# A change to a kernel

A Trainium2 kernel in raw Bass. Each change is traced through the code before it is run; then its result is given, and at the end why.

## The inputs

From the reference program:

~~~python
D_MODEL = 1024
BATCH = 1
SEQ = 512
DEPTH = 1
CHUNK = 64
N_LEFT_CHUNKS = 8
BAND = (N_LEFT_CHUNKS + 1) * CHUNK
D_MIX = D_MODEL
D_ATTN = D_MIX // 2
HEAD_DIM = 64
N_HEADS = D_ATTN // HEAD_DIM
D_POOL = D_MIX - D_ATTN
POOL_WINDOWS = (2, 4, 8, 16)
N_POOL_GROUPS = len(POOL_WINDOWS)
POOL_GROUP_DIM = D_POOL // N_POOL_GROUPS
REL_CLIP = 128
N_REL = 2 * REL_CLIP + 1
D_FF = 2816
D_IN = 3 * D_ATTN + D_POOL
EPS = 1e-6
NEG_INF = -1e30
N_DIFF_HEADS = 4
DIFF_HEAD_DIM = 64
DIFF_V_DIM = 2 * DIFF_HEAD_DIM
DIFF_WIDTH = N_DIFF_HEADS * DIFF_V_DIM
N_MLSTM_HEADS = 4
MLSTM_QK_DIM = 64
MLSTM_V_DIM = 128
MLSTM_WIDTH = N_MLSTM_HEADS * MLSTM_V_DIM
MIX_WIDTH = DIFF_WIDTH + MLSTM_WIDTH
CONV_WIDTH = 4
Q_BLOCK = 128
D_FF_2 = 4 * D_MODEL
ROPE_THETA = 10000.0
IN_WIDTH = sum(IN_SIZES)
IN_OFFSETS = tuple(int(o) for o in np.cumsum(IN_SIZES)[:-1])
CONV_CH = 2 * N_MLSTM_HEADS * MLSTM_QK_DIM
_drawn_inputs = setup_inputs
def setup_inputs(seed=0):
    out = dict(first_inputs(seed))
    for name, value in second_inputs(seed + 1).items():
        if name != "x":
            out[name + "_2"] = value
    return out
def setup_inputs(seed=0):
    import zlib
    import numpy as np
    out = dict(_drawn_inputs(seed))
    spreads = {}
    factors = {'q_norm': 4.405, 'k_norm': 4.821, 'conv_b_2': 8.0, 'b_igate_2': 8.0, 'lambda_k2_2': 6.17}
    for name, (base, spread) in spreads.items():
        noise = np.random.default_rng([zlib.crc32(name.encode()), seed]).standard_normal(out[name].shape)
        drawn = base * np.exp(spread * noise) if base else spread * noise
        out[name] = __import__('jax').numpy.asarray(drawn.astype(out[name].dtype))
    for name, factor in factors.items():
        out[name] = (out[name] * factor).astype(out[name].dtype)
    return out
~~~

## The kernel

This version passes the check below. Parts that the changes do not touch are left out, as marked.

~~~python
from contextlib import ExitStack
import numpy as np
import concourse.bass as bass
from concourse import mybir
ALU = mybir.AluOpType
ACT = mybir.ActivationFunctionType
F32 = mybir.dt.float32
F32R = mybir.dt.float32r
P = 128
S = 512
TT = S // P
D = 1024
DT = D // P
EPS = 1e-6
BIG = 1e30
N_REL, REL_ROW = 257, 384
FF = 2816
FF2 = 4096
HALF = 16
# ... lines 20 to 67 left out
FT = FF // P
# ... lines 69 to 83 left out
GEN, _ = numbered([("f1", 8), ("m1", 8), ("f2", 8), ("m2", 8), ("f3", 32)])
X_NEW, _ = numbered([("input", 8), ("f2", 8), ("post", 4)])
X_ORDER = (0, 1, 6, 7, 3, 2, 4, 5)
X_TURNED, _ = numbered([("input", 8), ("m2", 8)])
TOKEN_SQ, _ = numbered([("input", 4), ("mix", 8), ("x", 4), ("out", 8)])
TOKEN_STD, _ = numbered([("mix", 4), ("out", 4)])
F3_ORDER = (0, 4, 1, 5, 2, 6, 3, 7)
SQ, _ = numbered([("m1", 8), ("f2", 8), ("m2", 16)])
SPREAD, _ = numbered([("f1", 1), ("m1", 1), ("f2", 1), ("m2", 1)])
NORM = {n: i for i, n in enumerate(["m1", "f2", "m2"])}
GAINS = ["ffn1_norm", "mix_norm", "ffn2_norm", "final_norm", "norm_mix_pre_2", "norm_mlp_pre_2"]
def build(nc, t):
    with ExitStack() as ctx:
# ... lines 97 to 268 left out
        bank = [ctx.enter_context(nc.psum_tensor(f"bank{i}", [P, S], F32)) for i in range(8)]
# ... lines 270 to 278 left out
        x_new, xt_hi, xt_lo = sem("x_new"), sem("xt_hi"), sem("xt_lo")
# ... lines 280 to 282 left out
        z_ready, s_ready, t_ready, hid_hi, hid_done = sem("z_ready"), sem("s_ready"), sem("t_ready"), sem("hid_hi"), sem("hid_done")
# ... lines 284 to 333 left out
        def sp_up(sp, name, mats, ht0, tiles):
# ... lines 335 to 353 left out
            with sp.Fori(first, tiles // per) as it:
# ... lines 355 to 364 left out
        def sp_cols(sp, name, m, tiles, col0):
            for j in range(tiles):
# ... lines 367 to 483 left out
        def _(act):
# ... lines 485 to 548 left out
            def up(name, dst, gated, head=None):
                per = 2 if gated else 4
                tiles = FT - HALF if (gated and name.endswith("1")) else HALF
                def turn(it):
                    for j in range(per):
# ... lines 554 to 567 left out
                        else:
                            nxt(j)
                            act.wait_ge(acc_free, val(RES[name] + j + 1))
                            if c >= 2:
                                act.wait_ge(hid_done, val(c - 1))
# ... lines 573 to 579 left out
                with act.Fori(0 if head is None else 1, tiles // per) as it:
# ... lines 581 to 630 left out
            def bias_load(h):
                if h >= 4:
                    act.wait_ge(a_biased, 2 * TT * (h // 2 - 1))
                for row0, width in ((0, 192), (64, 256)):
                    at = REL_ROW * h + P - 1 - row0
                    first = rel_rep_dram[row0:row0 + 1, at:at + 1].copy()
# ... lines 637 to 831 left out
                act.wait_ge(acc_free, RES["mv"] + k + 1)
                act.copy(mv_plain[:, k, :, 0:P], mv_raw[:, k, :].rearrange("p (h c) -> p h c", h=MH)).then_inc(mv_ready, 1)
            act.wait_ge(x_spilled, 16 * TT)
            for w in range(4 * DH + 8):
                if w in (0, 2, 4, 6, 8):
                    split_hi(BLK["mqk"] + w // 2 + AHEAD)
                if w in (11, 13, 15, 19):
                    value_raw((11, 13, 15, 19).index(w))
                if w < 4 * DH:
                    d_expo(2 * w)
                    d_expo(2 * w + 1)
                if w == 9:
                    split_hi(BLK["mv"] + 3)
                if 2 <= w < 4 * DH + 2:
                    d_keep_turned(w - 2)
                if 10 <= w < 14:
                    act.wait_ge(c_sum, w - 9)
                    act.activation(mqk_raw[:, w - 10, :], c_acc[:, w - 10, :], ACT.Tanh, scale=0.5).then_inc(c_tanh, 1)
                if w == 20:
                    act.wait_ge(g_cols, 1)
                    act.activation(floor_col[:], comb_col, ACT.Exp, scale=-1.0).then_inc(m_floor, 1)
                    split_hi(BLK["mo"])
                if w == 21:
                    split_hi(BLK["mo"] + 1)
                if w == 22:
                    m_expo(0)
                if w >= 11 and (w - 11) % TT == 0:
                    d_square((w - 11) // TT)
            value_copy(0)
            value_copy(1)
            def m_squares(h, half):
                act.wait_ge(m_ncp, 2 * h + half + 1)
                for j in (2 * half, 2 * half + 1):
                    i = TT * h + j
                    if i >= 8:
                        act.wait_ge(m_nsq, i - 7)
                    act.activation(m_sqs[:, i % 8, :], m_num[:, h, half, j % 2 * MV:j % 2 * MV + P], ACT.Square, scale=float(P) ** -0.5,
                                   accum_out=m_ss[:, i:i + 1]).then_inc(m_nsq, 1)
            def gate_tanh(i):
                act.wait_ge(acc_free, RES["mo"] + i + 1)
                act.activation(gate_o[:, i, :], gate_o[:, i, :], ACT.Tanh, scale=0.5).then_inc(mo_tanh, 1)
            def d_normed_hi(h):
                act.wait_ge(e_full, h + 1)
                act.copy(part[1][:, 4 + h, :], d_full[:, h % 2, :]).then_inc(e_hi, 1)
            for u in range(MH * TT + 5):
                if u + 1 < MH * TT:
                    m_expo(u + 1)
                if u < 2:
                    value_copy(u + 2)
                if u == 4:
                    act.wait_ge(e_rturned, 1)
                    act.copy(rstd_rows[0:DH, :], bank[2][0:DH, :]).then_inc(e_rows_hi, 1)
                if u in (2, 6, 9, 12, 15):
                    split_hi(BLK["mo"] + 2 + (2, 6, 9, 12, 15).index(u))
                if u in (7, 9, 11, 13):
                    d_normed_hi(u // 2 - 3)
                if u in (5, 9, 13, 17):
                    gate_tanh(u // 4 - 1)
                if u >= 5 and u % 2 == 1 and (u - 5) // 2 < 2 * MH:
                    m_squares(*divmod((u - 5) // 2, 2))
            act.wait_ge(m_var, 1)
            act.activation(m_dn[:], m_dn[:], ACT.Sqrt).then_inc(m_std, 1)
            for h in range(MH):
                act.wait_ge(m_norm, h + 1)
                act.activation(part[0][:, h, :], m_full[:, h % 2, :], ACT.Identity, scale=mlstm_gain[:, h:h + 1]).then_inc(m_hi, 1)
                if h == 1:
                    split_hi(BLK["out2"] + 1 + AHEAD)
            for t_ in range(TT):
                act.dma_start(x_rows[:, t_, :], x_spill[:, t_, :]).then_inc(x_returned[t_], 16)
            def mix_square(c, t_):
                act.wait_ge(acc_ready, RES["out2"] + TT * c + t_ + 1)
                if c or t_ >= 2:
                    act.wait_ge(token_sq, TOKEN_SQ["mix"] + TT * c + t_ - 1)
                act.activation(sq[:, t_ % 2, :], out2_bank(c, t_)[:], ACT.Square, scale=float(D) ** -0.5,
                               accum_out=mix_ss[:, c, t_:t_ + 1]).then_inc(token_sq, 1)
            def mix_deviation(t_):
                act.wait_ge(token_sq, TOKEN_SQ["mix"] + TT + t_ + 1)
                act.wait_ge(q_ready, 1)
                act.activation(mix_std[:, t_:t_ + 1], mix_ss[:, 1, t_:t_ + 1], ACT.Sqrt, bias=mix_ss[:, 0, t_:t_ + 1]).then_inc(token_std, 1)
            def mix_hi(t_):
# ... lines 912 to 919 stand in the diff
                act.wait_ge(x_new, X_NEW["post"] + t_ + 1)
                act.wait_ge(token_sq, TOKEN_SQ["x"] + t_)
                act.activation(square_row, x_rows[:, t_, :], ACT.Square, scale=float(D) ** -0.5,
                               accum_out=pre_ss[:, t_:t_ + 1]).then_inc(token_sq, 1)
            for j in range(3):
                split_hi(BLK["out2"] + 4 + j)
            for t_ in range(TT):
                mix_square(0, t_)
            split_hi(BLK["out2"] + 7)
            for t_ in range(2):
                mix_square(1, t_)
                mix_deviation(t_)
            split_hi(BLK["f3_up0"])
            for t_ in range(2):
                mix_hi(t_)
                mix_square(1, 2 + t_)
                mix_deviation(2 + t_)
            split_hi(BLK["f3_up0"] + 1)
            for t_ in range(2, TT):
                mix_hi(t_)
            def x_square_at(j):
                if j < TT:
                    x_square(j)
            def f3_splits(name, c, extra=None):
                for j in range(8):
                    split_hi(BLK[name] + 8 * c + j + AHEAD)
                    if extra is not None:
                        extra(j)
            up("f3_up0", part[0], False, lambda: None)
            for c in range(2):
                f3_splits("f3_dn0", c, x_square_at if c == 0 else None)
            up("f3_up1", part[0], False)
            def out_square(c, t_):
                act.wait_ge(o_sum, TT * c + t_ + 1)
                act.wait_ge(token_sq, TOKEN_SQ["out"] + max(TT * c + t_ - 1, 0))
                act.activation(sq[:, t_ % 2, :], f3_half(t_, c), ACT.Square, scale=float(D) ** -0.5,
                               accum_out=out_ss[:, c, t_:t_ + 1]).then_inc(token_sq, 1)
            f3_splits("f3_dn1", 0)
            for j in range(2):
                split_hi(BLK["f3_dn1"] + 8 + j + AHEAD)
            for t_ in range(TT):
                out_square(0, t_)
            for j in range(2, 6):
                split_hi(BLK["f3_dn1"] + 8 + j + AHEAD)
            act.wait_ge(q_ready, 3)
            for t_ in range(TT):
                out_square(1, t_)
                act.wait_ge(token_sq, TOKEN_SQ["out"] + TT + t_ + 1)
                act.activation(out_std[:, t_:t_ + 1], out_ss[:, 1, t_:t_ + 1], ACT.Sqrt, scale=pre_q[:, 1, t_:t_ + 1],
                               bias=out_ss[:, 0, t_:t_ + 1]).then_inc(token_std, 1)
        @block.vector
        def _(dve):
            chained = [0]
            def link(ins):
                chained[0] += 1
                ins.then_inc(v1, 1)
                dve.wait_ge(v1, chained[0])
            def split_lo(b, it=None, step=0):
                if it is None:
                    if b >= NBLK:
                        return
                    dve.wait_ge(w_hi, b + 1)
                else:
                    dve.wait_ge(w_hi, it * step + (b + 1))
                beside = it is None and b == BLK["gate"]
                for n, piece in enumerate(block_parts(b, it)):
                    low = gate_low(n) if beside else piece(w_low[b % RING])
                    last = dve.tensor_tensor(low, piece(w_raw[b % RING]), piece(w_high[b % RING]).bitcast(F32), ALU.subtract)
                last.then_inc(w_lo, 1)
            def result(r):
                dve.wait_ge(acc_ready, r + 1)
                return bank[r % BANKS]
            def residual_lo(gen, n, g, dst):
                dve.wait_ge(xt_hi, GEN[gen] + n + 1)
                dve.scalar_tensor_tensor(dst[:, 8 + n, :], x[:, n, :], gains[:, g, n:n + 1], dst[:, n, :].bitcast(F32),
                                         ALU.mult, ALU.subtract).then_inc(xt_lo, 1)
            def norm(name):
                dve.wait_ge(std_ready, SPREAD[name] + 1)
                if SPREAD[name] > 0:
                    dve.wait_ge(bc_ready, SPREAD[name])
# ... lines 1000 to 1003 left out
            def up(name, dst, gated, head=None):
                per = 2 if gated else 4
                tiles = FT - HALF if (gated and name.endswith("1")) else HALF
                def turn(it):
                    for j in range(per):
# ... lines 1009 to 1035 left out
                        dve.tensor_tensor(low_of(dst, place, idx, it), ff_t[:, j % 2, :], place.bitcast(F32), ALU.subtract).then_inc(hid_done, 1)
# ... lines 1037 to 1040 left out
                with dve.Fori(0 if head is None else 1, tiles // per) as it:
# ... lines 1042 to 1060 left out
            for n in range(DT):
                dve.wait_ge(xt_hi, GEN["f1"] + n + 1)
                dve.scalar_tensor_tensor(part[0][:, 8 + n, :], x_bank(n)[:], gains[:, 0, n:n + 1], part[0][:, n, :].bitcast(F32),
                                         ALU.mult, ALU.subtract).then_inc(xt_lo, 1)
# ... lines 1065 to 1496 left out
            def mix_lo(t_):
                for i, n in enumerate(F3_ORDER):
                    dve.wait_ge(xt_hi, GEN["f3"] + DT * t_ + i + 1)
                    dve.scalar_tensor_tensor(f3_in(n)[1][:, t_ * P:(t_ + 1) * P], turn_bank(t_, n),
                                             gains[:, 5, n:n + 1], f3_in(n)[0][:, t_ * P:(t_ + 1) * P].bitcast(F32),
                                             ALU.mult, ALU.subtract).then_inc(xt_lo, 1)
# ... lines 1503 to 1632 left out
            pool.tensor_tensor(head_rstd[:, 0:TT * DH], head_std[:, 0:TT * DH], exponents, ALU.pow).then_inc(e_rec, 1)
        @block.tensor
        def _(pe):
            def parts(region, k):
                return part[region][:, k, :], part[region][:, 8 + k, :]
            def finish(mm):
                mm.then_inc(acc_ready, 1)
            def norm_stat(name, sums=1):
                pe.wait_ge(sq_added, SQ[name] + DT * sums)
                for s_ in range(sums):
                    for i in range(TT):
                        mm = pe.matmul(bank[4][:, s_ * TT + i:s_ * TT + i + 1], sq_sum[:, s_, i * P:(i + 1) * P],
                                       const[:, C_ONES:C_ONES + 1], start=True, stop=True)
                mm.then_inc(stat_ready, 1)
            def norm_spread(name):
                n = SPREAD[name]
                col = TT if name == "m2" else 0
                pe.wait_ge(recip_ready, n + 1)
                if n > 0:
                    pe.wait_ge(rstd_ready, n)
                else:
                    pe.wait_ge(x_new, X_NEW["input"] + X_ORDER.index(3) + 1)
                for i in range(TT):
                    mm = pe.matmul(bank[5][:, i * P:(i + 1) * P], r_col[:, col + i:col + i + 1].broadcast_to([P, P]), CI(C_IDENT),
                                   start=True, stop=True)
                mm.then_inc(bc_ready, 1)
            def tile(b, r, src, k0=0, nk=8, skip=0, start=True, stop=True, need=None, m=P, order=None):
                hi, lo = w_tiles(b)
                for at, k in enumerate(order or range(nk)):
                    if need is not None:
                        need(k0 + k)
                    x_hi, x_lo = src(k0 + k)
                    mm = split3(pe, bank[r % BANKS][0:m, :], hi[:, skip + k, 0:m], lo[:, skip + k, 0:m], x_hi, x_lo,
                                start and at == 0, stop and at == nk - 1, at == 0)
                return mm
            def side_by_side(name, tiles, k, src, need=None, very_first=False):
                if need is not None:
                    need(k)
                x_hi, x_lo = src(k)
                for j in range(tiles):
                    b, r = BLK[name] + j, RES[name] + j
                    if k == 0:
                        block_ready(pe, b)
                        free_bank(pe, r)
                    hi, lo = w_tiles(b)
                    new = (j == 0 and not very_first) if k == 0 else (k == DT - 1 and j > 0)
                    mm = split3(pe, bank[r % BANKS][:], hi[:, k, :], lo[:, k, :], x_hi, x_lo, k == 0, k == DT - 1, new)
                    if k == DT - 1:
                        finish(mm)
            def up(name, src, gated, gen=None, after=(), done=0):
                tiles = 2 * (FT - HALF if name.endswith("1") else HALF) if gated else HALF
                def turn(it):
                    side = done if it is None else 0
                    if it is None and gated:
                        side = 1
                        for k in range(DT):
                            side_by_side(name, side, k, src, lambda k: pe.wait_ge(xt_lo, GEN[gen] + k + 1), BLK[name] == 0)
                        after[0]()
                    for q in range(side, RING):
                        b, r = BLK[name] + q, RES[name] + q
                        block_ready(pe, b, it, RING)
                        free_bank(pe, r, it, RING)
                        if it is None and BLK[name] == 0 and q >= 2:
                            pe.wait_ge(x_new, X_NEW["input"] + (X_ORDER.index(6) + 1 if q == 2 else DT))
                        need = None
                        if it is None and q == (2 if BLK[name] == 0 else side):
                            need = (lambda k: after[1]() if k == 4 else None) if gated else gen
                        finish(tile(b, r, src, need=need, order=None if gated else F3_ORDER))
                if gen is not None:
                    turn(None)
                with pe.Fori(0 if gen is None else 1, tiles // RING) as it:
                    turn(it)
            def down(name, blocks, hid, h0, tiles):
                def turn(it):
                    for j in range(BANKS):
                        r = RES[name] + j
                        free_bank(pe, r, it, BANKS)
                        for c in range(blocks):
                            b = BLK[name] + j * blocks + c
                            block_ready(pe, b, it, BANKS * blocks)
# ... lines 1713 to 1720 stand in the diff
                with pe.Fori(0, DT // BANKS) as it:
                    turn(it)
            def columns(name, n, src, after=None, need=None, first=0, within=None, order=None):
                for i in range(first, n):
                    block_ready(pe, BLK[name] + i)
                    free_bank(pe, RES[name] + i)
                    finish(tile(BLK[name] + i, RES[name] + i, src, need=need if i == 0 else within if i == 1 else None, order=order))
                    if after is not None:
                        after(i)
            def values(name, region, after=None):
                for j in range(4):
                    b = BLK[name] + j
                    block_ready(pe, b)
                    hi, lo = w_tiles(b, S)
                    for kk in range(2):
                        k = 2 * j + kk
                        x_hi, x_lo = parts(region, k)
                        for i in range(TT):
                            if k == 0:
                                free_bank(pe, RES[name] + i)
                            mm = split3(pe, bank[(RES[name] + i) % BANKS][:], x_hi[:, i * P:(i + 1) * P], x_lo[:, i * P:(i + 1) * P],
                                        hi[:, kk, :], lo[:, kk, :], k == 0, k == DT - 1, kk == 0 and i == 0)
                            if k == DT - 1:
                                finish(mm)
                        if after is not None:
                            after(k)
            def keep_busy(n, out):
                for _ in range(n):
                    pe.transpose(out[:, 0:P], CI(C_IDENT), CI(C_IDENT))
            pe.wait_ge(ident_in, 16)
            keep_busy(10, bank[1])
            for n in range(DT):
                if n == 2:
                    keep_busy(14, bank[1])
                if n % 2 == 0:
                    pe.wait_ge(x_in[n // 2], 16)
                if n >= 6:
                    pe.wait_ge(x_new, X_NEW["input"] + n - 5)
                for i in range(TT):
                    mm = pe.transpose(x_bank(n)[:, i * P:(i + 1) * P], x_tok[:, i, n * P:(n + 1) * P], CI(C_IDENT))
                mm.then_inc(x_turned, 1)
            def lam_sum():
                pe.wait_ge(lam_made, 1)
                pe.matmul(bank[5][:, 0:2], const[0:64, C_ONES:C_ONES + P], lam_pr[0:64, :], start=True, stop=True).then_inc(lam_summed, 1)
            def norm_steps(name):
                return (lambda: norm_stat(name) if name != "f1" else None, lambda: norm_spread(name))
            def ffn(f, region, hid):
                src = lambda k: parts(region, k)
                up(f"f{f}_up0", src, True, f"f{f}", norm_steps(f"f{f}"))
                down(f"f{f}_dn0", 2, hid, HID[f"f{f}_up0"], HALF)
                up(f"f{f}_up1", src, True)
                down(f"f{f}_dn1", 1, hid, HID[f"f{f}_up1"], FT - HALF)
            ffn(1, 0, 1)
            def head_stat(i):
                pe.wait_ge(y_lo, i + 1)
                pe.wait_ge(pads_zero, 2)
                to_rows = head_sums_at[:, P - 2 * i:2 * P - 2 * i]
                pe.matmul(bank[4][:], to_rows, part[2][:, 4 + i % 2, :], start=i == 0, stop=False)
                pe.matmul(bank[4][:], to_rows, part[2][:, 6 + i % 2, :], start=False, stop=i == 7).then_inc(h_stat, 1)
            def turn_rstd(dst, n, ready, done):
                pe.wait_ge(ready, 1)
                for t_ in range(TT):
                    mm = pe.transpose(dst[0:n, t_ * P:(t_ + 1) * P], head_rstd[:, n * t_:n * (t_ + 1)], CI(C_IDENT))
                mm.then_inc(done, 1)
            def after_qk(i):
                if i == 0:
                    norm_stat("m1")
                if i >= 3:
                    head_stat(i - 3)
            lam_sum()
            x_in1 = lambda k: parts(0, k)
            columns("qk", 8, x_in1, after_qk, need=lambda k: pe.wait_ge(xt_lo, GEN["m1"] + k + 1),
                    within=lambda k: norm_spread("m1") if k == 4 else None)
            def after_v(k):
                for i in ((5,), (6, 7), (), (), (), (), (), ())[k]:
                    head_stat(i)
                if k == 3:
                    pe.wait_ge(h_rows_lo, 1)
                for i in ((), (), (), (0, 1), (2, 3), (4, 5), (6, 7), ())[k]:
                    head_spread(i)
# ... lines 1801 to 1873 left out
            def a_spread_sums(p):
# ... lines 1875 to 1877 left out
                for q in range(TT):
                    for c in range(2):
                        at = 8 * p + TT * c + q
                        mm = pe.matmul(bank[2][64 * c:64 * (c + 1), q * P:(q + 1) * P], a_rec[:, at:at + 1].broadcast_to([P, 64]),
# ... lines 1882 to 1937 left out
            for k in range(DT):
                pe.wait_ge(xt_lo, GEN["m2"] + k + 1)
# ... lines 1940 to 2092 left out
                    pe.wait_ge(m_lo, k - 3)
            def m_turn(h):
                pe.wait_ge(m_scaled, h + 1)
                if h == 0:
                    pe.wait_ge(m_prod, MH * TT)
                if h >= 2:
                    pe.wait_ge(m_norm, h - 1)
                for t_ in range(TT):
                    mm = pe.transpose(bank[4 + h % 2][:, t_ * P:(t_ + 1) * P], m_tok[:, h % 2, t_, :], CI(C_IDENT))
                mm.then_inc(m_turned, 1)
            def out2_step(c, t_, k, new):
                hi, lo = w_tiles(BLK["out2"] + 4 * c + k // 2, S)
                m_hi, m_lo_ = mix2(k)
                cols = slice(t_ * P, (t_ + 1) * P)
                mm = split3(pe, out2_bank(c, t_)[:], m_hi[:, cols], m_lo_[:, cols], hi[:, k % 2, :], lo[:, k % 2, :],
                            k == 0, k == DT - 1, new)
                if k == DT - 1:
                    finish(mm)
            def out2_first(k):
                if k % 2 == 0:
                    block_ready(pe, BLK["out2"] + k // 2)
                mix2_in(k)
                for t_ in range(TT):
                    out2_step(0, t_, k, t_ == 0 and k % 2 == 0)
            def turn_mixed(t_):
                pe.wait_ge(x_new, X_NEW["post"] + t_ + 1)
                if t_ == 0:
                    pe.wait_ge(acc_free, RES["out2"] + TT)
                if t_ == 2:
                    pe.wait_ge(acc_free, RES["out2"] + TT + 2)
                if t_ == 3:
                    pe.wait_ge(xt_lo, GEN["f3"] + DT * 2)
                for n in range(DT):
                    mm = pe.transpose(turn_bank(t_, n), x_rows[:, t_, n * P:(n + 1) * P], CI(C_IDENT))
                mm.then_inc(p_turned, 1)
            pe.wait_ge(m_ncp, 2 * MH)
            pe.wait_ge(m_exp, TT * MH)
            pe.wait_ge(e_full, DH)
            pe.wait_ge(acc_free, RES["out2"])
            for k in range(4):
                out2_first(k)
                if k >= 2:
                    m_turn(k - 2)
            for k in range(4, DT):
                if k < 6:
                    m_turn(k - 2)
                out2_first(k)
            for k in range(3):
                if k % 2 == 0:
                    block_ready(pe, BLK["out2"] + 4 + k // 2)
                for t_ in range(2):
                    out2_step(1, t_, k, t_ == 0 and k == 0)
            for k in range(2):
                for t_ in range(2, TT):
                    if k == 0:
                        pe.wait_ge(acc_free, RES["out2"] + 4 - t_)
                    out2_step(1, t_, k, False)
            for t_ in range(2):
                for k in range(3, DT):
                    if t_ == 0 and k % 2 == 0:
                        block_ready(pe, BLK["out2"] + 4 + k // 2)
                    out2_step(1, t_, k, t_ == 0 and k == 3)
            for t_ in range(2, TT):
                for k in range(2, DT):
                    out2_step(1, t_, k, t_ == 3 and k in (4, 6))
                    if t_ == 2 and k == 4:
                        turn_mixed(0)
                    if t_ == 3 and k == 2:
                        turn_mixed(1)
            def up_half(q, half, x_ready):
                hi, lo = w_tiles(BLK["f3_up0"] + q)
                out = bank[(RES["f3_up0"] + q) % BANKS]
                cols = slice(2 * P * half, 2 * P * (half + 1))
                for at, k in enumerate(F3_ORDER):
                    if at in x_ready:
                        pe.wait_ge(xt_lo, x_ready[at])
                    x_hi, x_lo = f3_in(k)
                    mm = split3(pe, out[:, cols], hi[:, k, :], lo[:, k, :], x_hi[:, cols], x_lo[:, cols],
                                half == 0 and at == 0, half == 1 and at == DT - 1, half == 0 and at == 0 and q == 0 or half == 1 and at == 0 and q == 1)
                return mm
# ... lines 2173 to 2179 stand in the diff
            finish(up_half(0, 1, {at: turned_by(3, at) for at in range(DT)}))
            finish(up_half(1, 1, {}))
            def token_step(name, c, t_, k, new):
                hi, lo = w_tiles(BLK[name] + 8 * c + k // 2, S)
                cols = slice(t_ * P, (t_ + 1) * P)
                mm = split3(pe, f3_bank(c, t_)[:], part[0][:, k, cols], part[2][:, k, cols], hi[:, k % 2, :], lo[:, k % 2, :],
                            k == 0, k == HALF - 1, new)
                if k == HALF - 1:
                    finish(mm)
            def token_down(name, c, hid, last):
                for k in range(last):
                    if c == 0 and k == 0:
                        pe.wait_ge(hid_done, HID[hid] + HALF - 2)
                    if c == 0 and k == HALF - 2:
                        pe.wait_ge(hid_done, HID[hid] + HALF)
                    if k % 2 == 0:
                        block_ready(pe, BLK[name] + 8 * c + k // 2)
                    for t_ in range(TT):
                        token_step(name, c, t_, k, t_ == 0 and k % 2 == 0)
            up("f3_up0", f3_in, False, lambda k: None, done=2)
            token_down("f3_dn0", 0, "f3_up0", HALF)
            token_down("f3_dn0", 1, "f3_up0", HALF)
            up("f3_up1", f3_in, False)
            token_down("f3_dn1", 0, "f3_up1", HALF)
            token_down("f3_dn1", 1, "f3_up1", HALF // 2)
            b = BLK["f3_dn1"] + 8
            for k in range(8, 12):
                if k % 2 == 0:
                    block_ready(pe, b + k // 2)
                for t_ in range(2):
                    token_step("f3_dn1", 1, t_, k, t_ == 0 and k == 8)
            for t_ in range(TT):
                for k in range(12 if t_ < 2 else 8, HALF):
                    if t_ == 0 and k % 2 == 0:
                        block_ready(pe, b + k // 2)
                    token_step("f3_dn1", 1, t_, k, False)
_INS = ["x", "ffn1_norm", "ffn1_w_gate", "ffn1_w_up", "ffn1_w_down", "mix_norm", "w_in", "q_norm", "k_norm", "rel_bias",
        "pool_w", "pool_scale", "w_out", "ffn2_norm", "ffn2_w_gate", "ffn2_w_up", "ffn2_w_down", "final_norm",
        "norm_mix_pre_2", "w_in_2", "conv_w_2", "conv_b_2", "b_igate_2", "b_fgate_2", "lambda_q1_2", "lambda_k1_2",
        "lambda_q2_2", "lambda_k2_2", "diff_norm_2", "mlstm_norm_2", "w_out_2", "norm_mix_post_2", "norm_mlp_pre_2",
        "w_up_2", "w_down_2", "norm_mlp_post_2"]
def kernel(**inputs):
    import concourse.bacc as _bacc
    from concourse.bass_utils import run_bass_kernel_spmd as _run
    nc = _bacc.Bacc("TRN2", target_bir_lowering=False, num_devices=1)
    arrays, t = {}, {}
    for name in _INS + ["const"]:
        a = shape_constants() if name == "const" else np.ascontiguousarray(inputs[name])
        arrays[f"in_{name}"] = a
        t[name] = nc.dram_tensor(f"in_{name}", a.shape, mybir.dt.from_np(a.dtype), kind="ExternalInput").ap()
    t["out"] = nc.dram_tensor("out_0", (1, S, D), F32, kind="ExternalOutput").ap()
    build(nc, t)
    r = _run(nc, [arrays], core_ids=[0])
    return r.results[0]["out_0"]
~~~

## The check

Each version is built for the chip and then run in the instruction-level simulator with its race detector on. The run must end, and the outputs must be finite and agree with the reference within bounds. A version can fail by a data race, a semaphore race, a deadlock, NaN or inf, wrong values, a read of memory that it has not written, or a refusal by the build. The simulator fills memory that was never written with NaN and refuses most reads of bytes that still belong to an earlier tile.

## Change 1, to the kernel above

~~~diff
--- before.py
+++ after.py
@@ -912,8 +912,6 @@
                 for i, n in enumerate(F3_ORDER):
                     if i == 0:
                         act.wait_ge(p_turned, t_ + 1)
-                    if i >= 2:
-                        act.wait_ge(xt_lo, GEN["f3"] + DT * t_ + i - 1)
                     act.activation(f3_in(n)[0][:, t_ * P:(t_ + 1) * P], turn_bank(t_, n),
                                    ACT.Identity, scale=gains[:, 5, n:n + 1]).then_inc(xt_hi, 1)
             def x_square(t_):
@@ -1713,8 +1711,8 @@
                             def need(k):
                                 if k == 0:
                                     pe.wait_ge(hid_done, h0 + tiles - 2)
-                                if k == tiles - 2:
-                                    pe.wait_ge(hid_done, h0 + tiles)
+                                if k >= tiles - 2:
+                                    pe.wait_ge(hid_done, h0 + k + 1)
                             nk = min(8, tiles - 8 * c)
                             mm = tile(b, r, lambda k: (part[hid][:, k, :], part[2][:, k, :]), 8 * c, nk, 8 - nk, c == 0, c == blocks - 1, need=need)
                         finish(mm)
@@ -2173,7 +2171,7 @@
             turned_by = lambda t_, at: GEN["f3"] + DT * t_ + at + 1
             turn_mixed(2)
             block_ready(pe, BLK["f3_up0"])
-            up_half(0, 0, {0: turned_by(1, DT - 1)})
+            up_half(0, 0, {at: turned_by(1, at) for at in range(DT)})
             turn_mixed(3)
             block_ready(pe, BLK["f3_up0"] + 1)
             up_half(1, 0, {})
~~~

### Trace

1. The hunks.
- Hunk 1, ScalarE `mix_hi`: drops `act.wait_ge(xt_lo, GEN["f3"] + DT * t_ + i - 1)` for `i >= 2`. It touches `xt_lo`, `xt_hi`, the PSUM reads of `turn_bank(t_, n)` and the writes of `f3_in(n)[0]`.
- Hunk 2, TensorE `down`: the wait on `hid_done` for `h0 + tiles` at `k == tiles - 2` becomes `h0 + k + 1` at each `k >= tiles - 2`. It touches `part[hid]` and `part[2]`.
- Hunk 3, `up_half(0, 0, ...)`: one wait for `turned_by(1, DT - 1)` becomes eight waits, `turned_by(1, at)`. It touches `xt_lo` and `f3_in(k)`, columns 0:256.

2. Hunk 1, the numbers. The `GEN` list gives `GEN["f3"]` = 8+8+8+8 = 32, assuming `numbered` gives running starts; `turned_by` uses it that way. For `t_ = 0` the removed wait asked `xt_lo >= 33` at `i = 2` and `>= 38` at `i = 7`; for `t_ = 3, i = 7` it asked 62. `mix_lo` raises `xt_lo` to `32 + 8*t_ + i + 1` with step `i`. So ScalarE step `i` was held until VectorE step `i - 2` had finished.

3. Does that wait guard SBUF bytes? ScalarE step `i` writes `f3_in(n)[0][:, t_ * P:(t_ + 1) * P]` with `n = F3_ORDER[i]`. VectorE step `i - 2` reads the high part and writes the low part of `F3_ORDER[i - 2]`. The pairs are (0, 1), (4, 5), (1, 2), (5, 6), (2, 3), (6, 7), always two different tiles. VectorE's own read of the high part keeps `dve.wait_ge(xt_hi, GEN["f3"] + DT * t_ + i + 1)`. `f3_in` is left out; `up_half` reads it as one high and one low tile per `k`. No SBUF pair depends on the removed line.

4. Does it guard PSUM banks? Both engines read `turn_bank(t_, n)`, each [128, 128] fp32 on all partitions, 512 bytes per partition. Eight of them make 4096 bytes. The definition of `turn_bank` is left out. With `F3_ORDER = (0, 4, 1, 5, 2, 6, 3, 7)` the steps alternate between n 0..3 and n 4..7, which fits four tiles of 512 bytes filling one 2 KiB bank each. The removed wait at distance two then separates the two engines on the same bank.

5. The bank count, independent of the layout. `turn_mixed(0)` and `turn_mixed(1)` are issued while the `out2` accumulations for `c = 1` hold banks, each `out2_bank(c, t_)[:]` being a whole bank. `turn_mixed(1)` has no `xt_lo` wait, so its tiles cannot overlay those of `t_ = 0`. Sixteen tiles plus live accumulators share eight banks, so several tiles lie in one bank.

6. Trip `t_ = 0` after the change. ScalarE waits once, `act.wait_ge(p_turned, 1)`, then issues all eight activations with no further wait. After step 0 it raises `xt_hi` to 33. VectorE then starts its `scalar_tensor_tensor` on `turn_bank(0, 0)`. ScalarE goes on to n = 4, then n = 1 at step 2, with nothing tying it to VectorE. Every VectorE step `j` is now unordered against every ScalarE step `i > j`, so any two tiles in one bank form an unordered pair. The Trainium skill, "PSUM — Partial Sum Buffer", states that two engines on the same bank and quadrant at once collide, read against read included, even at disjoint columns. The same pattern repeats for `t_ = 1, 2, 3`. This is a PSUM bank conflict between ScalarE and VectorE.

7. Hunk 2. With `tiles = HALF = 16`: `k = 0` waits `h0 + 14`, `k = 14` waits `h0 + 15`, `k = 15` waits `h0 + 16`. With `tiles = FT - HALF = 22 - 16 = 6`: `h0 + 4`, then `k = 4` waits `h0 + 5`, `k = 5` waits `h0 + 6`. `tile` passes `need(k0 + k)` with `k0 = 8 * c`, so `k` is the global tile. VectorE raises `hid_done` once per tile on the `tensor_tensor` that writes the low part and reads the high part `place`. The passing wait of `h0 + tiles - 2` for tiles 0..13 matches tile `k` being done at `h0 + k + 1`. Each tile's read follows its count, and the largest value is unchanged, so no hang arises here.

8. Hunk 3. Columns 0:256 are tokens `t_ = 0` and 1. Step `at` reads `k = F3_ORDER[at]` after `xt_lo >= 32 + 8 + at + 1`: 41 at `at = 0`, 48 at `at = 7`. That is the increment of `mix_lo(1)` step `at`, the writer of that very tile; all of `mix_lo(0)` lies at 33..40, below it.

9. Hunk 3, the output bank. `up_half` has no `free_bank`, and its matmuls into `bank[(RES["f3_up0"] + 0) % BANKS]` now start at 41 instead of 48, while reads of `turn_bank(1, n)` continue. If that bank holds `t_ = 1` tiles, TensorE's write collides with them. `RES`, `BANKS` and `turn_bank` are left out. `turn_mixed(3)` waits `xt_lo >= 48`, so it appears to reuse those banks itself; this stays open, and it would be a race as well.

10. Weighing. Hunk 2 and the SBUF side of hunk 3 close on their counts. The unordered ScalarE and VectorE reads in step 6 exist on every schedule, first in `mix_hi(0)` against `mix_lo(0)`, ahead of the possible fault in step 9. The forecast is a race report on a PSUM bank; a pass would need the detector to allow two readers in one bank.

Verdict before the run: it fails with a data race (chance of passing: 17 in 100).

### Result

The version failed with a data race.

~~~text
PsumBankConflict: PSUM bank conflict (core 0): DVE READ(bank2) and the earlier Activation READ(bank2) both use PSUM bank 2, partitions 0-31, and nothing orders them: the earlier instruction is Activation instruction #698 and engine DVE is only synchronized with Activation instructions through #692.
Prior Instruction I-2174 : ACT Activation out=[dt.float32r@region1_set+1536:[[8192, 128], [1, 128]]] in=[dt.float32@bank2_set+384:[[512, 128], [1, 128]], 0, dt.float32@gains_set+43:[[48, 128], [1, 1]], 0] func=ActivationFunctionType.Identity  update:S[xt_hi]++1
Current Instruction I-4165 : DVE TensorScalarPtr wait:S[xt_hi]>=33 out=[dt.float32r@region1_set+4096:[[8192, 128], [1, 128]]] in=[dt.float32@bank2_set:[[512, 128], [1, 128]], dt.float32@gains_set+40:[[48, 128], [1, 1]], dt.float32@region1_set:[[8192, 128], [1, 128]]] op0=AluOpType.mult reverse0=False op1=AluOpType.subtract reverse1=False apply_transpose=False is_tensor_scalar_addr=False is_scalar_tensor_tensor=True is_tensor_tensor_scan=False negate_second_output=False  update:S[xt_lo]++1
~~~

## Trying a fix

Step 6 found it: in bank 2, VectorE I-4165 reads n = 0 after `xt_hi` >= 33, while ScalarE I-2174 (#698, n = 3, `i` = 6) is ordered only through #692. Hunk 1 removed the backward wait; ScalarE must again wait for VectorE step `i - 2`.

~~~diff
--- before.py
+++ after.py
@@ -913,4 +913,6 @@
                     if i == 0:
                         act.wait_ge(p_turned, t_ + 1)
+                    if i >= 2:
+                        act.wait_ge(xt_lo, GEN["f3"] + DT * t_ + i - 1)
                     act.activation(f3_in(n)[0][:, t_ * P:(t_ + 1) * P], turn_bank(t_, n),
                                    ACT.Identity, scale=gains[:, 5, n:n + 1]).then_inc(xt_hi, 1)
~~~

ScalarE step 2 again waits for 33 on `xt_lo`, step 6 for 37, so each bank passes between the two readers in turn. No cycle arises, since VectorE step `i - 2` needs only ScalarE step `i - 2`. Hunk 2 closes on its counts. The risk is hunk 3: matmuls start at 41, and would collide if their left-out bank held tokens of `t_ = 1`. The 48 in `turn_mixed(3)` suggests those tiles likely lie elsewhere, so a pass is favoured. Chance of passing: 83 in 100.

The patched version passed the check.

The run confirms that the restored wait orders the reads, and that hunks 2 and 3 pass beside it; neither was tested alone, and the patched version was not run on a chip. The patch cures the fault. It gives up hunk 1 entirely, and with it ScalarE's freedom to run further ahead of VectorE. The forecast's placing of the `t_ = 1` tiles, and of tiles in banks passed in turn, guessed at the left-out `turn_bank`.

## Why change 1 failed

The rule that decides the case is in the Trainium skill, "PSUM — Partial Sum Buffer": two engines must not access one bank and quadrant at once, reads included, even at different columns. Before the change, the wait on `xt_lo` protected these reads; the two engines may still overlap on neighbouring steps, which likely use different banks.

A chip would be harmed where the reads overlap in time: that page reports status 1004 and wrong read data (not run here).

The trace in hindsight. Steps 4 and 6 decided it, and both hold.

Steps 3, 4, 5 and 9 rested on the left-out `f3_in`, `turn_bank`, `RES` and `BANKS`; step 7 assumed one `hid_done` increment per tile. Step 5 also took the missing `xt_lo` wait in `turn_mixed(1)` as proof that its tiles do not overlay those of `t_ = 0`; its wait on `x_new` might order them, and the VectorE lines that raise `x_new` are left out. The message supports the part of step 4's layout that it shows, and settles step 10's doubt: the detector refuses two unordered readers in one bank.

Step 9's possible TensorE collision is not reported: the patched version keeps the eight `turned_by(1, at)` waits and the new `hid_done` waits, and passes. That holds for the simulator only.

To carry over. When a change removes a wait between two of TensorE, ScalarE and VectorE, check whether both access the same PSUM bank and quadrant, by reads or writes, even where they share no bytes. Such a wait may be what keeps the two engines out of that bank and quadrant at once.
